# A change to a kernel

A Trainium2 kernel in Tile. Each change is traced through the code before it is run; then its result is given, and at the end why.

## The inputs

From the reference program:

~~~python
D_MODEL = 1024
BATCH = 1
SEQ = 1024
DEPTH = 1
GRID_W = 64
CTX_LEN = 256
SSD_EXPAND = 2
D_INNER = SSD_EXPAND * D_MODEL
SSD_HEADDIM = 64
SSD_HEADS = D_INNER // SSD_HEADDIM
SSD_GROUPS = 4
SSD_STATE = 128
SSD_CONV = 5
SSD_CHUNK = 128
D_BC = SSD_GROUPS * SSD_STATE
D_XBC = D_INNER + 2 * D_BC
POOL_WINDOWS = (2, 4, 8, 16)
POOL_WIDTH = D_MODEL
POOL_GROUPS = len(POOL_WINDOWS)
POOL_GROUP_DIM = POOL_WIDTH // POOL_GROUPS
IN_SPLITS = (D_INNER, D_INNER + D_XBC, D_INNER + D_XBC + 2 * SSD_HEADS,
             D_INNER + D_XBC + 2 * SSD_HEADS + POOL_WIDTH)
IN_COLS = IN_SPLITS[-1] + 2 * D_MODEL
MOE_GROUPS = 4
MOE_EXPERTS_PER_GROUP = 8
MOE_EXPERTS = MOE_GROUPS * MOE_EXPERTS_PER_GROUP
MOE_TOP_K = 2
D_EXPERT = 512
MOE_BLOCK = 256
DEEPNORM_ALPHA = (2.0 * DEPTH) ** 0.25
DEEPNORM_BETA = (8.0 * DEPTH) ** -0.25
NORM_EPS = 1e-5
kernel_name = 'hybrid_ssd_pool_hmoe_prefix_dit'
~~~

The reference program's inputs, by name, type and shape:

~~~text
x: float32 [1, 1024, 1024]
c: float32 [1, 1024]
ctx: float32 [1, 256, 1024]
c_ctx: float32 [1024]
w_ada: float32 [1, 1024, 6144]
b_ada: float32 [1, 6144]
w_in: float32 [1, 1024, 8256]
b_gate: float32 [1, 2048]
conv_w: float32 [1, 5, 3072]
conv_b: float32 [1, 3072]
dt_bias: float32 [1, 2, 32]
a_log: float32 [1, 2, 32]
d_skip: float32 [1, 32]
ssd_norm_g: float32 [1, 2048]
pool_w: float32 [1, 4, 256, 256]
pool_scale: float32 [1, 1024]
w_branch_a: float32 [1, 2048, 1024]
w_branch_b: float32 [1, 1024, 1024]
w_out: float32 [1, 1024, 1024]
ln1_g: float32 [1, 1024]
ln1_b: float32 [1, 1024]
ln2_g: float32 [1, 1024]
ln2_b: float32 [1, 1024]
w_router_group: float32 [1, 1024, 4]
b_router_group: float32 [1, 4]
w_router_expert: float32 [1, 4, 1024, 8]
b_router_expert: float32 [1, 4, 8]
w_expert_gate: float32 [1, 32, 1024, 512]
w_expert_up: float32 [1, 32, 1024, 512]
w_expert_down: float32 [1, 32, 512, 1024]
~~~

## The kernel

This version passes the check below. Parts that the changes do not touch are left out, as marked.

~~~python
import math
from contextlib import ExitStack
import numpy as np
import concourse.bacc as bacc
import concourse.bass as bass
import concourse.tile as tile
from concourse import mybir
from concourse.bass_utils import run_bass_kernel_spmd
F32 = mybir.dt.float32
F32R = mybir.dt.float32r
I32 = mybir.dt.int32
AF = mybir.ActivationFunctionType
OP = mybir.AluOpType
AX = mybir.AxisListType
PSUM = bass.MemoryType.PSUM
DRAM = bass.MemoryType.DRAM
P = 128
D = 1024
KD = D // P
L = 1024
LC = 256
NT = L // P
NCT = LC // P
GW = 64
GR = L // GW
DI = 2048
NH = 32
NU = DI // P
NG = 4
UPG = NU // NG
# ... lines 31 to 38 left out
NEG_BIG = -1.0e30
FIXED = (29, 30, 31)
FIX_CAP = 32
FIX_BASE = {e: i * FIX_CAP for i, e in enumerate(FIXED)}
NR = NE - len(FIXED)
N256, N192, N128, N64, N32 = 1, 4, 8, 12, 4
assert N256 + N192 + N128 + N64 + N32 == NR
# ... lines 46 to 50 left out
def _plan():
    row0 = ROW0
    r = 0
    kinds = {"D": [], "E": [], "S": [], "P": [], "Q": []}
    while r < NR:
        ne = max(1, P // CAPS[r])
        n = -(-CAPS[r] // P)
        k = "D" if CAPS[r] == 256 else "E" if CAPS[r] == 192 else {1: "S", 2: "P", 4: "Q"}[ne]
        kinds[k].append((r, row0, n, ne, k == "E"))
        row0 += n * P
        r += ne
    for c in SEQ:
        ORDER.append(kinds[c].pop(0))
    assert not any(kinds.values())
    return row0
NSTAT = _plan()
NOV = 24
NBLK = NSTAT // P + NOV
NXE = 4
RCT_N = 352
SLOT = 2048
NSA, NSB = 2, 14
NSP = 5
# ... lines 74 to 81 stand in the diff
BP_LOW = [(9, "l"), (9, "h"), (8, "l"), (8, "h"), (7, "l"), (7, "h"), (6, "l")]
BP_MID = [(i, m) for i in range(4) for m in "hl"]
BP_HIGH = [(6, "h"), (5, "l"), (5, "h"), (4, "l"), (4, "h")]
NBW = 2
LAG = 5
XE_AT = 14
NL = 3
N_GA = (14, 15)
ZDV = (1, 2)
SSD_DB = 2
WO_B, WO_A = (3, 7), (2, 5)
POOL_SEQ = (2, 3, 6, 7, 4, 5, 0, 1)
TAIL_P, TAIL_G = (2, 4, 5, 6), (0, 1, 2, 3, 4, 5, 6)
HP = 300
PS_BUFS = {"mm": 4, "tr": 1, "st": 1, "py": 2}
SM_C = 0
# ... lines 98 to 101 left out
SM_DS = SM_G + 16
SM_BG = SM_DS + 16
SM_PS = SM_BG + 16
# ... lines 105 to 107 left out
C_ID, C_PRE, C_SUF, C_SSUF, C_SPRE, C_ONE = range(6)
def emit(tc, ins, out, dbg=None, stop=99):
    nc = tc.nc
    es = ExitStack()
    with es:
        _emit(tc, nc, es, ins, out, dbg or (lambda *a: None), stop)
def bcast_rows(ap2d, n=P):
    return bass.AP(tensor=ap2d.tensor, offset=ap2d.offset, ap=[[0, n]] + [list(x) for x in ap2d.ap])
def _emit(tc, nc, es, ins, out, dbg, stop):
    V, S, G, T, Q = nc.vector, nc.scalar, nc.gpsimd, nc.tensor, nc.sync
    def pool(name, bufs=1, side=None):
        return tc.tile_pool(name=name, bufs=bufs, side=side, reuse_waits="tile")
    const = es.enter_context(tc.tile_pool(name="const", bufs=1))
    dram = es.enter_context(tc.tile_pool(name="dram", bufs=1, space=DRAM))
    psum = es.enter_context(tc.tile_pool(name="psum", bufs=1, space=PSUM))
    def bank(tag, dtype=F32):
        return psum.tile([P, 512], dtype, name=tag, bufs=PS_BUFS[tag])
    def quad(tag):
        return bank(tag).rearrange("p (a b) -> p a b", a=4)
    sm = const.tile([P, SM_N], F32, name="sm")
    Q.dma_start(sm, ins["sm"])
    cst = const.tile([P, 6, P], F32, name="cst")
    ident = cst[:, C_ID, :]
    ones = cst[:, C_ONE, :]
    eps_c = const.tile([P, 1], F32, name="eps_c")
    G.memset(eps_c, EPS)
    def smc(i, n=1):
        return sm[:, i:i + n]
    sr_d = dram.tile([64, L], F32, name="sr_d")
    yz_d = dram.tile([NU, P, L], F32, name="yz_d")
    yp_d = dram.tile([KD, P, L], F32, name="yp_d")
    mod_d = dram.tile([1, 4 * D], F32, name="mod_d")
    r0_d = dram.tile([L, D], F32, name="r0_d")
    h2_d = dram.tile([L, D], F32, name="h2_d")
    y2_d = dram.tile([2 * L, D], F32, name="y2_d")
    ga_d = dram.tile([2 * KD, P, L], F32, name="ga_d")
    def split(hi, lo, src, dve=False):
        if dve:
            V.tensor_copy(hi, src)
        else:
            S.activation(hi, src, AF.Copy)
        V.tensor_sub(lo, src, hi.bitcast(F32))
    def mm3(ps, lh, ll, rh, rl, start, stop, **kw):
        T.matmul(ps, lh, rh, start=start, stop=False, **kw)
        T.matmul(ps, lh, rl, start=False, stop=False, **kw)
        return T.matmul(ps, ll, rh, start=False, stop=stop, **kw)
# ... lines 154 to 159 stand in the diff
    hl = hpool.tile([P, KD, L], F32R, name="hl")
    ch = hpool.tile([P, KD, LC], F32R, name="ch")
    cl = hpool.tile([P, KD, LC], F32R, name="cl")
    tmx = hpool.tile([P, 2, NT, 64], F32, name="tmx")
    gst = hpool.tile([P, NT, 64], F32, name="gst")
    wtc = hpool.tile([P, NCT, 64], F32, name="wtc")
    cs = hpool.tile([P, KD, 32], F32, name="cs")
    wpool = mx.enter_context(pool("wpool"))
    def load_block(src):
        raw = wpool.tile([P, KD, P], F32, name="wraw", bufs=NWR)
        Q.dma_start(raw.rearrange("p k c -> p (k c)"), src)
        hi = wpool.tile([P, KD, P], F32R, name="whi", bufs=2)
        lo = wpool.tile([P, KD, P], F32R, name="wlo", bufs=2)
        with tc.high_priority(offset=HP):
            split(hi, lo, raw)
        return hi, lo
    w_blk = ins["w_blk"]
    def block_mm(hi, lo):
        res = []
        for q in range(2):
            ps = bank("mm")
            for k in range(KD):
                mm3(ps, hi[:, k, :], lo[:, k, :], hh[:, k, q * 512:(q + 1) * 512],
                    hl[:, k, q * 512:(q + 1) * 512], k == 0, k == KD - 1)
            res.append(ps)
        return res
    def block_mm_ctx(hi, lo):
        ps = bank("mm")
        for k in range(KD):
            mm3(ps[:, :LC], hi[:, k, :], lo[:, k, :], ch[:, k, :], cl[:, k, :], k == 0, k == KD - 1)
        return ps
    def ada_mm(ps, wa, k, n, start, stop):
        for q in range(n):
            T.matmul(ps[32 * q:32 * q + 32], cs[:, k, :], wa[:, q * 512:(q + 1) * 512], start=start, stop=stop)
    p1x = ExitStack()
    p1 = p1x.enter_context(pool("p1"))
    def t8(shape, name, dtype=F32):
        return p1.tile([P] + shape, dtype, name=name, tag="b8", bufs=NB8)
    def t5(shape, name, dtype=F32):
        return p1.tile([P] + shape, dtype, name=name, tag="b5", bufs=NB5)
    def t4(shape, name, dtype=F32):
        return p1.tile([P] + shape, dtype, name=name, tag="b4", bufs=NB4)
    def t2(shape, name, dtype=F32):
# ... lines 203 to 208 stand in the diff
        Q.dma_start(wa, ins["w_ada"][k * P:(k + 1) * P, 0:2 * D])
        if k == 0:
            Q.dma_start(cst, ins["cst"])
        ada_mm(pada, wa, k, 4, k == 0, k == KD - 1)
    hi, lo = load_block(ins["w_dt"])
    xts = []
    for t in range(NT + NCT):
        xt = (t5 if t in T5_XT else t4)([D], "xt")
        src = ins["x"][t * P:(t + 1) * P] if t < NT else ins["ctx"][(t - NT) * P:(t - NT + 1) * P]
        Q.dma_start(xt, src)
        xts.append(xt)
    mrow = t2([512], "mrow")
    V.tensor_copy(mrow, pada)
    mod = p1.tile([P, 4, 4, 2], F32, name="mod")
    pt = quad("tr")
    for i in range(4):
        T.transpose(pt[:, i], mrow[:, i * P:(i + 1) * P], ident)
    V.tensor_tensor(mod, pt.rearrange("p i (q r) -> p q i r", r=32)[:, :, :, 0:2],
                    smc(SM_BADA, 16).rearrange("p (q i) -> p q i", q=4).unsqueeze(3).to_broadcast([P, 4, 4, 2]),
# ... lines 228 to 230 left out
    dbg("mod", mod)
    V.tensor_scalar(smc(SM_CW, 24 * (KCONV + 1)), smc(SM_CW, 24 * (KCONV + 1)), 0.5, None, op0=OP.mult)
    V.tensor_scalar(smc(SM_BG, 24), smc(SM_BG, 24), 0.5, None, op0=OP.mult)
    LT = L + LC
    NTT = NT + NCT
    nh = [0]
    def to_h(grp, k):
        j, dh, dl, o = (0, hh, hl, grp[0] * P) if grp[0] < NT else (1, ch, cl, 0)
        w = len(grp) * P
        pt = quad("mm")
        for i, t in enumerate(grp):
            T.transpose(pt[:, i, :], xts[t][:, k * P:(k + 1) * P], ident)
        hf = t2([512], "hf")
        pv = pt.rearrange("p a b -> p (a b)")[:, :w]
        if nh[0] % 3 == 2:
            S.activation(hf[:, :w], pv, AF.Identity, scale=mod[:, 8 + k, j:j + 1], bias=mod[:, k, j:j + 1])
        else:
            V.tensor_scalar(hf[:, :w], pv, mod[:, 8 + k, j:j + 1], mod[:, k, j:j + 1], op0=OP.mult, op1=OP.add)
        S.activation(dh[:, k, o:o + w], hf[:, :w], AF.Copy)
        (V if nh[0] % 3 == 1 else G).tensor_tensor(dl[:, k, o:o + w], hf[:, :w], dh[:, k, o:o + w].bitcast(F32),
                                                   op=OP.subtract)
        nh[0] += 1
    pd = [bank("py"), bank("py"), bank("st")]
# ... lines 254 to 256 left out
    for q in range(2):
        for k in range(KD):
            mm3(pd[q], hi[:, k, :], lo[:, k, :], hh[:, k, q * 512:(q + 1) * 512], hl[:, k, q * 512:(q + 1) * 512],
                k == 0, k == KD - 1)
            to_h(grps[q + 1], k)
    for k in range(KD):
        mm3(pd[2][:, :LC], hi[:, k, :], lo[:, k, :], ch[:, k, :], cl[:, k, :], k == 0, k == KD - 1)
    dbg("hh", hh.bitcast(F32)); dbg("hl", hl.bitcast(F32))
    dbg("ch", ch.bitcast(F32)); dbg("cl", cl.bitcast(F32))
    xr = t5([LT], "xr")
    for q, ps in enumerate(pd):
        w = 512 if q < 2 else LC
        S.activation(xr[:, q * 512:q * 512 + w], ps[:, :w], AF.Identity, bias=smc(SM_DTB))
    def dt_chain():
        neg_a = p1.tile([P, 1], F32, name="neg_a")
        S.activation(neg_a, smc(SM_AL), AF.Exp)
# ... lines 273 to 275 left out
        S.activation(u, u, AF.Exp, scale=-1.0)
        w1 = t5([LT], "w1")
        V.tensor_scalar(w1, u, 1.0, None, op0=OP.add)
# ... lines 279 to 282 left out
        V.tensor_tensor(u, u, w1, op=OP.mult)
        V.tensor_tensor(ln, ln, u, op=OP.subtract)
        V.scalar_tensor_tensor(ln, xr, 0.0, ln, op0=OP.max, op1=OP.add)
# ... lines 286 to 308 left out
        def sums(which, ctx=False):
            ps = bank("st").rearrange("p (c h) -> p c h", h=64)
            for dr in range(2):
                sl = slice(dr * 32, dr * 32 + 32)
# ... lines 313 to 324 left out
        ps = sums((C_SSUF, C_SPRE), ctx=True)
        V.tensor_tensor(wtc, tm[:, NT:, 64:], ps[:, 0:NCT], op=OP.add)
        S.activation(wtc, wtc, AF.Exp)
        ps = sums((C_PRE, C_SUF))
        V.tensor_tensor(tmx[:, 0], tm[:, 0:NT, 64:], ps, op=OP.subtract)
        ps = sums((C_SSUF, C_SPRE))
        V.tensor_tensor(tmx[:, 1], tm[:, 0:NT, 64:], ps, op=OP.add)
        S.activation(tmx[:, 1], tmx[:, 1], AF.Exp)
        ps = sums((C_ONE, C_ONE))
        S.activation(gst[:, :, 0:32], ps[:, :, 0:32], AF.Exp)
        for c in range(NT):
            S.activation(gst[:, c, 32:], ps[:, NT - 1 - c, 32:], AF.Exp)
    dts = {}
    invs = {}
    def pool_block(b, ps):
# ... lines 340 to 343 left out
        if b % 2 == 0:
            invs[g] = t4([L], "inv")
            Q.dma_start(invs[g], bcast_rows(ins["inv"][g]))
        inv = invs[g]
        G.memset(ub[:, 0:hw], 0.0)
        G.memset(ub[:, hw + GR:hw + GR + hw], 0.0)
        for q in range(2):
            S.activation(ub[:, hw + 8 * q:hw + 8 * q + 8].rearrange("p r w -> p (r w)"), ps[q], AF.Copy)
        a = ub
        n = GR + kw
        st = 1
        while 2 * st < kw:
            n -= st
            bb = t8([GR + 16, GW], "us")
            G.tensor_tensor(bb[:, 0:n], a[:, 0:n], a[:, st:st + n], op=OP.add)
            a = bb
            st *= 2
        uc = t5([GR, GW + 16], "uc")
        G.memset(uc[:, :, 0:hw], 0.0)
        G.memset(uc[:, :, hw + GW:hw + GW + hw], 0.0)
        (G if kw <= 4 else V).tensor_tensor(uc[:, :, hw:hw + GW], a[:, 0:GR], a[:, st:st + GR], op=OP.add)
        a = uc
        n = GW + kw
        st = 1
        while st < kw:
            n -= st
            bb = t5([GR, GW + 16], "ud")
            V.tensor_tensor(bb[:, :, 0:n], a[:, :, 0:n], a[:, :, st:st + n], op=OP.add)
            a = bb
            st *= 2
        df = t4([L], "df")
# ... lines 375 to 377 left out
        dh = t4([L], "dh", F32R)
        dl = t4([L], "dl", F32R)
        split(dh, dl, df)
        dts[b] = (dh, dl)
    def pool_mix(g):
        raw = t2([2, 256], "pwr")
        Q.dma_start(raw, ins["pool_w"][g].rearrange("(k p) d -> p k d", p=P))
        phi = t2([2, 256], "phi", F32R)
        plo = t2([2, 256], "plo", F32R)
        split(phi, plo, raw)
        for m in range(2):
            for q in range(2):
                pq = bank("py")
                sl = slice(q * 512, q * 512 + 512)
                for k in range(2):
                    xh, xl = dts[2 * g + k]
                    mm3(pq, phi[:, k, m * P:(m + 1) * P], plo[:, k, m * P:(m + 1) * P], xh[:, sl],
                        xl[:, sl], k == 0, k == 1)
# ... lines 396 to 401 stand in the diff
            pool_mix(POOL_SEQ[n - 1] // 2)
# ... lines 403 to 408 stand in the diff
        mx.close()
# ... lines 410 to 416 stand in the diff
        x0 = CO if ctx else 0
        n = x0 + L
        raw = sp.tile([P, CO + L + 4], F32, name="craw", bufs=1)
        G.memset(raw[:, 0:2], 0.0)
# ... lines 421 to 594 stand in the diff
    if stop <= 3:
        return
    kept = es.enter_context(pool("kept"))
    wk = kept.tile([P, 2, NT], F32, name="wk")
    xidx = kept.tile([P, NBLK], I32, name="xidx")
    yidx = kept.tile([P, NBLK], I32, name="yidx")
    xfix = kept.tile([P, 1], I32, name="xfix")
    tab = kept.tile([1, 64 + 1], I32, name="tab")
    m5 = kept.tile([P, D], F32, name="m5")
    def row(pool_, src, name, tag=None):
        t = pool_.tile([P, D], F32, name=name, tag=tag or name, bufs=1)
        Q.dma_start(t, bcast_rows(src))
        return t
    mg = ExitStack()
    mpool = mg.enter_context(pool("mpool"))
    NQ = 2
    TQ = L // NQ
# ... lines 612 to 614 left out
    m2 = mpool.tile([P, D], F32, name="m2")
    def load_wo(n, k0, k1, new):
        sl = slice(n * 512, (n + 1) * 512)
        for k in range(k0, k1, 2):
            raw = new().rearrange("p k c -> p (k c)").rearrange("p (k c) -> p k c", k=2)
            Q.dma_start(raw, ins["w_out"][k * P:(k + 2) * P, sl].rearrange("(k p) c -> p k c", p=P))
            G.tensor_tensor(raw, raw, m2[:, sl].unsqueeze(1).to_broadcast([P, 2, 512]), op=OP.mult)
            split(woh[n][:, k:k + 2], wol[n][:, k:k + 2], raw)
    with pool("b_sb", side="right") as bp:
        zt = {}
        for i, m in BP_LOW:
            zt[i, m] = bp.tile([P, 2, TQ], F32R, name="z%s%d" % (m, i))
        zraws = [bp.tile([P, 2, TQ], F32, name="zraw%d" % i) for i in range(2)]
        braws = [bp.tile([P, KD, P], F32, name="braw%d" % i) for i in range(NBRAW)]
        for i, m in BP_MID + BP_HIGH:
            zt[i, m] = bp.tile([P, 2, TQ], F32R, name="z%s%d" % (m, i))
        def ring(tiles):
            tiles.append(tiles.pop(0))
            return tiles[-1]
        def wpair(src):
            raw = ring(braws)
            Q.dma_start(raw.rearrange("p k c -> p (k c)"), src)
            hi = bp.tile([P, KD, P], F32R, name="bhi", bufs=NBW)
            lo = bp.tile([P, KD, P], F32R, name="blo", bufs=NBW)
# ... lines 639 to 644 stand in the diff
            zs = {}
            def load_z(src, u0, key):
                raw = ring(zraws)
                ld = Q.dma_start(raw, src[u0:u0 + 2, :, sl].rearrange("u p t -> p u t"))
                i = nz[0] % NZ
                nz[0] += 1
                zh, zl = zt[i, "h"], zt[i, "l"]
                split(zh, zl, raw, nz[0] in ZDV)
                zs[key + u0 // 2] = (zh, zl)
                return ld
            def products(ps, src, n0, nk):
                hi, lo = wpair(src)
                for k in range(KD):
                    zh, zl = zs[(n0 + k) // 2]
                    last = mm3(ps, hi[:, k, :], lo[:, k, :], zh[:, k % 2], zl[:, k % 2],
                               n0 % NU + k == 0, n0 % NU + k == nk - 1)
                return last
            def gates(db):
                gt = bp.tile([P, TQ], F32, name="gt", bufs=2)
                Q.dma_start(gt, ga_d[db, :, sl])
                return gt
            for u0 in range(0, KD, 2):
                load_z(yp_d, u0, NU // 2)
            for db in range(KD):
                pb = bank("mm")
                last = products(pb, ins["wb_blk"][db], NU, KD)
                gt = gates(KD + db)
# ... lines 672 to 682 stand in the diff
                        T.matmul(ps, ones, ssq[:, sl], start=True, stop=True)
                    V.tensor_scalar(ssq[:, sl], ps, 4.0 / DI, 16.0 * EPS, op0=OP.mult, op1=OP.add)
                    S.activation(ssq[:, sl], ssq[:, sl], AF.Sqrt)
                    V.reciprocal(ssq[:, sl], ssq[:, sl])
                if q == NQ - 1 and db in WO_B:
                    load_wo(0, 2 * WO_B.index(db), 2 * WO_B.index(db) + 2, lambda: ring(braws))
# ... lines 689 to 695 stand in the diff
                V.tensor_tensor(ms[q][:, db], ms[q][:, db], gt, op=OP.add)
                if q == NQ - 1 and db in WO_A:
                    k = 2 * (len(WO_B) + WO_A.index(db))
                    load_wo(0, k, k + 2, lambda: ring(braws))
    kp.close()
    def stats(pool_, r):
        st = pool_.tile([P, 2, V.BN_STATS_DIM], F32, name="bst", bufs=2)
        for n in range(2):
            V.bn_stats(st[:, n], r[n])
        ag = pool_.tile([P, V.BN_AGGR_DIM], F32, name="bag", bufs=2)
        V.bn_aggr(ag, st)
        rs = pool_.tile([P, 1], F32, name="brs", bufs=2)
        S.activation(rs, ag[:, 1:2], AF.Sqrt, bias=eps_c)
        V.reciprocal(rs, rs)
        return ag, rs
    ewa = es.enter_context(pool("ewa", side="right"))
    rg = ExitStack()
    gp = rg.enter_context(pool("gp", side="right"))
    r0g = row(gp, ins["ln"][0], "r0g")
    r0b = row(gp, ins["ln"][1], "r0b")
    lgt = gp.tile([P, NT, 36], F32, name="lgt")
    G2 = row(gp, mod_d[0, 2 * D:3 * D], "G2")
    B2 = row(gp, mod_d[0, D:2 * D], "B2")
    mhl = [[gp.tile([P, KD, P], F32R, name=n) for n in ("mh0", "ml0")]]
    ct = gp.tile([P, RCT_N], F32, name="rct")
    Q.dma_start(ct, ins["rct"])
    wr = gp.tile([P, KD, 36], F32, name="wr")
    Q.dma_start(wr, ins["w_r"].rearrange("(k p) e -> p k e", p=P))
    br = gp.tile([P, 36], F32, name="br")
    Q.dma_start(br, bcast_rows(ins["b_r"][0]))
# ... lines 726 to 731 left out
    G.memset(bsum[:, 0], 0.0)
    pos = bank("tr")[:, 0:NT * NE].rearrange("p (t e) -> p t e", e=NE)
    NF = len(FIXED)
    assert FIXED == tuple(range(NE - NF, NE)) and NF * FIX_CAP <= P
    pidf = bank("mm")[:, 0:4]
    ohhf = gp.tile([P, NT, 2, 4], F32R, name="ohhf")
    G.memset(ohhf.bitcast(F32), 0.0)
    def b2(a, n):
        return a.unsqueeze(2).to_broadcast([a.shape[0], a.shape[1], n])
    def b1_(a, n):
        return a.unsqueeze(1).to_broadcast([a.shape[0], n, a.shape[1]])
    def choose(t):
        def tl(shape, name):
            return gp.tile([P] + shape, F32, name=name, bufs=2)
        def first(src, vmax, iota, name):
            w = tl([src.shape[1]], name)
            V.scalar_tensor_tensor(w, src, vmax, iota, op0=OP.is_lt, op1=OP.add)
# ... lines 749 to 755 left out
        V.tensor_reduce(gmax, lg, axis=AX.X, op=OP.max)
        gi = first(lg, gmax, io4, "g")
        msk = tl([4], "msk")
        V.tensor_scalar(msk, io4, gi, NEG_BIG, op0=OP.not_equal, op1=OP.mult)
        lem = tl([NE], "lem")
        V.tensor_tensor(lem.rearrange("p (g e) -> p g e", g=4), le.rearrange("p (g e) -> p g e", g=4),
                        msk.unsqueeze(2).to_broadcast([P, 4, 8]), op=OP.add)
        V.tensor_reduce(v1, lem, axis=AX.X, op=OP.max)
        i1 = first(lem, v1, io32, "e1")
        V.tensor_scalar(o1, io32, i1, None, op0=OP.is_equal)
        V.scalar_tensor_tensor(lem, o1, 3.0 * NEG_BIG, lem, op0=OP.mult, op1=OP.add)
        V.tensor_reduce(v2, lem, axis=AX.X, op=OP.max)
        i2 = first(lem, v2, io32, "e2")
        A = gp.tile([P, NE], F32, name="A", bufs=LAG + 1)
        V.tensor_scalar(o2, io32, i2, None, op0=OP.is_equal)
        V.tensor_tensor(A, o1, o2, op=OP.add)
# ... lines 772 to 774 left out
    def place(t, A):
# ... lines 776 to 781 left out
        V.tensor_scalar(okf, pf, float(FIX_CAP), None, op0=OP.is_lt)
        pb = tl([NF], "pb")
        V.tensor_tensor(pb, pf, ct[:, 341:341 + NF], op=OP.add)
        of = tl([2, NF], "of")
# ... lines 786 to 790 left out
        V.tensor_reduce(lv, lp, axis=AX.X, op=OP.add)
        lo = lv[:, 0]
        V.tensor_copy(ohhf[:, t, :, 0], lv[:, 1])
        ohlf = gp.tile([P, 2, P], F32R, name="ohlf", bufs=1)
        last = V.tensor_tensor(ohlf, b1_(iop, 2), b2(lo, P), op=OP.is_equal)
# ... lines 796 to 798 left out
    def weights():
        S.activation(ge, ge, AF.Exp)
        pg = kept.tile([P, NT], F32, name="pg")
        V.tensor_reduce(pg, ge, axis=AX.X, op=OP.add)
# ... lines 803 to 809 left out
    with pool("o_sb") as op_:
# ... lines 811 to 813 left out
        b1 = op_.tile([P, D], F32, name="b1", tag="hx", bufs=2)
        V.tensor_scalar(G2, G2, 1.0, None, op0=OP.add)
        V.tensor_tensor(b1, r0b, G2, op=OP.mult)
        V.tensor_tensor(B2, B2, b1, op=OP.add)
        V.tensor_tensor(G2, G2, r0g, op=OP.mult)
# ... lines 819 to 821 left out
        for kk in range(2):
# ... lines 823 to 830 left out
        for kk in range(2):
# ... lines 832 to 840 left out
        V.tensor_scalar(r0g, r0g, ALPHA, None, op0=OP.mult)
        V.tensor_scalar(r0b, r0b, ALPHA, None, op0=OP.mult)
        def begin(t):
# ... lines 844 to 846 left out
            if t == 1:
                mhl.append([op_.tile([P, KD, P], F32R, name=n) for n in ("mh1", "ml1")])
            if t == 2 and NL == 3:
                mhl.append([op_.tile([P, KD, P], F32R, name=n, tag="wor", bufs=2) for n in ("mh2", "ml2")])
# ... lines 851 to 854 left out
        def wout(r, mh, ml, n, hi_first=False):
            sl = slice(n * 512, (n + 1) * 512)
# ... lines 857 to 935 left out
    PER = SLOT // 512
    NSTEP = 2 * KD + 2 * KE
    def load_w(evs):
        ne = len(evs)
        kc = PER // ne
        res = []
        for i0 in range(0, NSTEP, kc):
            w = wslot([ne, kc, 512])
            f = slice(i0 % PER * 512, (i0 % PER + kc) * 512)
            for i, ev in enumerate(evs):
                if isinstance(ev, int):
                    src = ins["w_e"][ev, i0 // PER, :, f]
                else:
                    src = ins["w_e"][bass.ds(ev, 1), i0 // PER, :, f].rearrange("a p f -> p (a f)")
                dst = w[:, i].rearrange("p k f -> p (k f)")
# ... lines 951 to 972 left out
    with pool("gq", side="right") as gq:
# ... lines 974 to 986 left out
        for w, src in late:
# ... lines 988 to 991 left out
        pc = bank("st")
# ... lines 993 to 1000 left out
        V.tensor_scalar(kr, kr, kc, None, op0=OP.is_gt)
        rk = tl([1], "rk", NE)
        V.tensor_reduce(rk, kr, axis=AX.X, op=OP.add)
        V.scalar_tensor_tensor(rk, fixed, 64.0, rk, op0=OP.mult, op1=OP.add)
# ... lines 1005 to 1014 left out
        V.tensor_tensor(rem, cc, cap, op=OP.subtract)
# ... lines 1016 to 1018 left out
        V.tensor_reduce(nb, nbx, axis=AX.X, op=OP.add)
# ... lines 1020 to 1029 left out
        T.matmul(rows, ones[e32], dg, start=True, stop=True)
# ... lines 1031 to 1036 left out
        V.tensor_tensor(sl_, sl_, pos, op=OP.add)
        V.tensor_tensor(o12, o12, sl_.unsqueeze(1).to_broadcast([P, 2, NT, NE]), op=OP.mult)
# ... lines 1039 to 1061 left out
        V.tensor_tensor(ovs, ovs, nb, op=OP.add)
        V.scalar_tensor_tensor(oh[:, 1], ct[e32, 0:NE], ovs, oh[:, 1], op0=OP.is_lt, op1=OP.mult)
        pt = bank("py")[0:1, 0:65]
# ... lines 1065 to 1073 left out
    for n, shape, bufs in (("ey", [D], 2), ("eh", [DE], 1), ("ehh", [4, P], 2), ("ehl", [4, P], 2), ("xh", [KD, P], 2),
                           ("xl", [KD, P], 2)):
        ep.tile([P] + shape, F32, name=n, bufs=bufs)
    def split_w(w, i):
        hi = ep.tile([P, 512], F32R, name="sh", bufs=NSP)
        lo = ep.tile([P, 512], F32R, name="sl", bufs=NSP)
        S.activation(hi, w, AF.Copy)
        V.tensor_tensor(lo, w, hi.bitcast(F32), op=OP.subtract)
        return hi, lo
    scat = []
    def block(idx, w, ne, W=P):
        exact = ne > 1
        R = ne * W
        H = P // 2
        xs = []
# ... lines 1089 to 1106 left out
        def product(pss, s0, ls, nk):
            tiles, kc = w
            for k in range(nk):
# ... lines 1110 to 1114 left out
                else:
                    hi, lo = split_w(wt[:, 0], k)
# ... lines 1117 to 1132 left out
        hs = []
        for pg, pu, y, (_, _, half) in zip(*pgu, ys, idx):
            h = ep.tile([P, DE], F32, name="eh", bufs=1)
            n = H if half else R
            if half:
                pg, pu = folded(y[0:H, 0:512], pg), folded(y[0:H, 512:], pu)
# ... lines 1139 to 1152 left out
        for n in range(2):
            pss = [bank("py") for _ in idx]
            product(pss, 2 * KD + n * KE, hs, KE)
            sl = slice(n * 512, (n + 1) * 512)
# ... lines 1157 to 1188 left out
    pys = {}
# ... lines 1190 to 1210 left out
    pys = {}
    for i, t in enumerate(TAIL_P):
        pys[t] = [bank(b) for b in (("mm", "mm"), ("mm", "mm"), ("py", "py"), ("tr", "st"))[i]]
# ... lines 1214 to 1216 left out
    for t in range(NT):
        x1 = r0t[t]
        y = ys[t]
        if t in TAIL_P:
            i = TAIL_P.index(t)
            src = pys[t]
# ... lines 1223 to 1226 left out
        else:
            for k in range(2):
                V.scalar_tensor_tensor(x1, y[:, k], wk[:, k, t:t + 1], x1, op0=OP.mult, op1=OP.add)
            src = [x1[:, 0:512], x1[:, 512:]]
# ... lines 1231 to 1239 left out
def layouts(x, c, ctx, c_ctx, w_ada, b_ada, w_in, b_gate, conv_w, conv_b, dt_bias, a_log, d_skip,
# ... lines 1241 to 1262 left out
    cst = np.stack([j == i, j <= i, j >= i, j > i, j < i, j >= 0 * i], axis=1).astype(f)
# ... lines 1264 to 1277 left out
    key = np.where(isfix, NEG_BIG, 31 - e)
# ... lines 1279 to 1295 left out
    def blocks(m, kt):
# ... lines 1297 to 1332 left out
~~~

## The check

Each version is built for the chip and then run in the instruction-level simulator with its race detector on. The run must end, and the outputs must be finite and agree with the reference within bounds. A version can fail by a data race, a semaphore race, a deadlock, NaN or inf, wrong values, a read of memory that it has not written, or a refusal by the build. The simulator fills memory that was never written with NaN and refuses most reads of bytes that still belong to an earlier tile. Tile gives a tile its slot at its first write; tiles of one tag take their slots in the order in which the code first writes them, while other ready work may be reordered; a deadlock over slots is found when the kernel is built.

## Change 1, to the kernel above

~~~diff
--- before.py
+++ after.py
@@ -74,8 +74,11 @@
 NB8, NB5, NB4, NB2 = 4, 5, 6, 5
 T5_XT = (2, 3, 4, 5)
 NWR = 1
-NCTB, NBTOK, NST, NRB, NK2 = 1, 1, 2, 2, 9
-GSH = 2
+NRB, NES, NK2 = 2, 6, 6
+AT_OLD = {"ctx": 2, "x0": 4, "x1": 6, "cst": 9, "s0": 14, "s1": 20, "s2": 26, "s3": 30}
+AT_NEW = {"bt": 8, "b0": 10, "b1": 12, "ctx": 14, "x0": 16, "x1": 18, "cst": 21, "s0": 25, "s1": 29, "s2": 33, "s3": 37,
+          "c0": 40, "c1": 43}
+G_POOL, G_TAIL = 6, 2
 NZ = 10
 NRR = 4
 NBRAW = 3
@@ -154,6 +157,7 @@
     kp = ExitStack()
     keep = kp.enter_context(pool("keep", side="right"))
     ssq = keep.tile([P, L], F32, name="ssq")
+    csk = keep.tile([P, KD], F32, name="csk")
     mx = ExitStack()
     hpool = mx.enter_context(pool("hpool"))
     hh = hpool.tile([P, KD, L], F32R, name="hh")
@@ -203,6 +207,7 @@
         return p1.tile([P] + shape, dtype, name=name, tag="b2", bufs=NB2)
     G.memset(cs, 0.0)
     S.activation(cs[:, :, 0:2], smc(SM_C, 16).rearrange("p (k c) -> p k c", c=2), AF.Silu)
+    V.tensor_copy(csk, cs[:, :, 0])
     pada = bank("py")
     for k in range(KD):
         wa = t8([2 * D], "wa")
@@ -396,6 +401,13 @@
                 yf = t2([512], "yf")
                 S.activation(yf, pq, AF.Copy, scale=smc(SM_PS + 2 * g + m))
                 Q.dma_start(yp_d[2 * g + m, :, sl], yf)
+    def gate(b, new):
+        hi, lo = load_block(w_blk[48 + b])
+        pg = block_mm(hi, lo)
+        for q in range(2):
+            gg = new([512], "gg")
+            S.activation(gg, pg[q], AF.Tanh, bias=smc(SM_BG + b), scale=0.5)
+            (Q if b < NU - G_TAIL else G).dma_start(ga_d[b, :, q * 512:(q + 1) * 512], gg)
     for n, b in enumerate(POOL_SEQ):
         ps = block_mm(*load_block(w_blk[40 + b]))
         if n and n % 2 == 0:
@@ -403,6 +415,8 @@
         pool_block(b, ps)
         if n == 0:
             dt_chain()
+        if n < G_POOL:
+            gate(n, t2)
     pool_mix(POOL_SEQ[-1] // 2)
     p1x.close()
     if stop <= 2:
@@ -410,7 +424,10 @@
         return
     spx = ExitStack()
     sp = spx.enter_context(pool("sp"))
+    order = ExitStack()
+    order.enter_context(tc.manual_schedule(engines={T.engine, Q.engine}))
     CO = LC + 4
+    gv = gst.rearrange("p c (d h) -> p c d h", d=2)
     def k2(shape, name, dtype=F32):
         return sp.tile([P] + shape, dtype, name=name, tag="k2", bufs=NK2)
     def conv(ps_list, b, name, ctx):
@@ -421,174 +438,242 @@
         G.memset(raw[:, n + 2:n + 4], 0.0)
         if ctx:
             G.memset(raw[:, LC + 2:LC + 6], 0.0)
-            S.activation(raw[:, 2:2 + LC], ps_list[2][:, :LC], AF.Copy)
         for q in range(2):
             S.activation(raw[:, x0 + 2 + q * 512:x0 + 514 + q * 512], ps_list[q], AF.Copy)
+        if ctx:
+            S.activation(raw[:, 2:2 + LC], ps_list[2][:, :LC], AF.Copy)
         o = sp.tile([P, CO + L if ctx else L], F32, name=name, tag={"bT": "xs"}.get(name, name),
-                    bufs={"xT": 2, "bT": 1, "cT": NCTB}[name])
+                    bufs=2 if name == "xT" else 1)
         S.activation(o, raw[:, 0:n], AF.Identity, scale=smc(SM_CW + b * KCONV), bias=smc(SM_CB + b))
         for j in range(1, KCONV):
             V.scalar_tensor_tensor(o, raw[:, j:j + n], smc(SM_CW + b * KCONV + j), o, op0=OP.mult, op1=OP.add)
         S.activation(raw[:, 0:n], o, AF.Tanh)
         V.scalar_tensor_tensor(o, raw[:, 0:n], 1.0, o, op0=OP.add, op1=OP.mult)
         return o
-    macc = [None]
-    def mod_rows(i):
-        s, k = i // KD, i % KD
-        if k == 0:
-            macc[0] = sp.tile([P, 512], F32, name="macc")
-            G.memset(macc[0], 0.0)
-            for q in range(4):
-                Q.dma_start(macc[0][32 * q:32 * q + 1], ins["b_ada_r"][:, (4 * s + q) * 512:(4 * s + q + 1) * 512])
-        ps = bank("tr")
-        for h in range(2):
-            wr = sp.tile([P, 1024], F32, name="wr", bufs=1)
-            c0 = 2 * D + s * 2048 + h * 1024
-            Q.dma_start(wr, ins["w_ada"][k * P:(k + 1) * P, c0:c0 + 1024])
-            ada_mm(ps[64 * h:64 * h + 64], wr, k, 2, True, True)
-        V.tensor_tensor(macc[0], macc[0], ps, op=OP.add)
-        if k == KD - 1:
-            for q in range(4):
-                Q.dma_start(mod_d[:, (4 * s + q) * 512:(4 * s + q + 1) * 512], macc[0][32 * q:32 * q + 1])
-    GLAST = G
-    def gate(b):
-        hi, lo = load_block(w_blk[48 + b])
-        pg = block_mm(hi, lo)
-        for q in range(2):
+    n_in = NU - G_TAIL - G_POOL
+    gates_of = [[G_POOL + un // 2] if un % 2 == 0 and un // 2 < n_in else [] for un in range(NU)]
+    gates_of[NU - 1] = list(range(NU - G_TAIL, NU))
+    blocks = [16, 32, 36]
+    for un in range(NU):
+        blocks += [16 + un + 1] if un + 1 < NU else []
+        blocks += [un] + [48 + b for b in gates_of[un]]
+        blocks += [32 + un // UPG + 1, 36 + un // UPG + 1] if un % UPG == UPG - 1 and un + 1 < NU else []
+    loaded = [load_block(w_blk[blocks[0]])]
+    at = [0]
+    steps = {}
+    def trio():
+        for f in steps.pop(at[0], ()):
+            f()
+        at[0] += 1
+    def products(b, ctx=False):
+        assert blocks.pop(0) == b
+        hi, lo = loaded.pop()
+        if blocks:
+            loaded.append(load_block(w_blk[blocks[0]]))
+        res = []
+        for q in range(3 if ctx else 2):
+            ps = bank("mm")
+            for k in range(KD):
+                trio()
+                if q < 2:
+                    sl = slice(q * 512, (q + 1) * 512)
+                    mm3(ps, hi[:, k, :], lo[:, k, :], hh[:, k, sl], hl[:, k, sl], k == 0, k == KD - 1)
+                else:
+                    mm3(ps[:, :LC], hi[:, k, :], lo[:, k, :], ch[:, k, :], cl[:, k, :], k == 0, k == KD - 1)
+            res.append(ps)
+        return res
+    def gate_in(b):
+        for q, ps in enumerate(products(48 + b)):
             gg = k2([512], "gg")
-            S.activation(gg, pg[q], AF.Tanh, bias=smc(SM_BG + b), scale=0.5)
-            (Q if b < NU - GSH else GLAST).dma_start(ga_d[b, :, q * 512:(q + 1) * 512], gg)
-    def group(g):
-        hi, lo = load_block(w_blk[32 + g])
-        bT = conv(block_mm(hi, lo) + [block_mm_ctx(hi, lo)], 16 + g, "bT", True)
-        hi, lo = load_block(w_blk[36 + g])
-        cT = conv(block_mm(hi, lo), 20 + g, "cT", False)
-        bt = sp.tile([P, NCT, P], F32, name="bt", bufs=1)
-        pt = quad("tr")
-        for c in range(NCT):
-            T.transpose(pt[:, c, :], bT[:, c * P:(c + 1) * P], ident)
-        V.tensor_copy(bt, pt[:, 0:NCT])
-        btok = sp.tile([P, NT, P], F32, name="btok", bufs=NBTOK)
-        cb = sp.tile([P, NT, P], F32, name="cb", bufs=1)
-        for q in range(2):
-            pt = quad("tr")
-            for i in range(4):
-                sl = slice(CO + (4 * q + i) * P, CO + (4 * q + i + 1) * P)
-                T.transpose(pt[:, i, :], bT[:, sl], ident)
-            V.tensor_copy(btok[:, 4 * q:4 * q + 4], pt)
-            pc = quad("tr")
-            for i in range(4):
-                sl = slice((4 * q + i) * P, (4 * q + i + 1) * P)
-                sb = slice(CO + (4 * q + i) * P, CO + (4 * q + i + 1) * P)
-                T.matmul(pc[:, i, :], bT[:, sb], cT[:, sl], start=True, stop=True)
-            V.tensor_copy(cb[:, 4 * q:4 * q + 4], pc)
-        return bt, btok, cb, cT
+            S.activation(gg, ps, AF.Tanh, bias=smc(SM_BG + b), scale=0.5)
+            stores.append((ga_d[b, :, q * 512:(q + 1) * 512], gg))
+    stores = []
+    def flush():
+        for dst, src in stores:
+            Q.dma_start(dst, src)
+        stores.clear()
     def x_block(u):
-        hi, lo = load_block(w_blk[16 + u])
-        return conv(block_mm(hi, lo) + [block_mm_ctx(hi, lo)], u, "xT", True)
-    gv = gst.rearrange("p c (d h) -> p c d h", d=2)
-    xTs = [x_block(0)]
+        return conv(products(16 + u, True), u, "xT", True)
+    def group_blocks(g):
+        return conv(products(32 + g, True), 16 + g, "bT", True), conv(products(36 + g), 20 + g, "cT", False)
+    xT_next = x_block(0)
+    bT, cT = group_blocks(0)
     for un in range(NU):
         g = un // UPG
-        if un % UPG == 0:
-            bt, btok, cb, cT = group(g)
-        xT = xTs.pop(0)
-        if un == 0:
-            dbg("xT0", xT[:, CO:])
-        st = sp.tile([P, NT, 2, P], F32, name="st", bufs=NST)
-        pt = quad("tr")
-        for c in range(NCT):
-            T.transpose(pt[:, c, :], xT[:, c * P:(c + 1) * P], ident)
-        cxs = k2([NCT, 2, P], "cxs")
-        for dr in range(2):
-            V.tensor_tensor(cxs[:, :, dr, :].rearrange("p c (h e) -> p c h e", h=2),
-                            pt[:, 0:NCT].rearrange("p c (h e) -> p c h e", h=2),
-                            wtc[:, :, dr * 32 + 2 * un:dr * 32 + 2 * un + 2].unsqueeze(3).to_broadcast(
-                                [P, NCT, 2, 64]), op=OP.mult)
-        pst = bank("st")[:, 0:256]
-        for c in range(NCT):
-            T.matmul(pst, bt[:, c, :], cxs[:, c].rearrange("p d e -> p (d e)"), start=(c == 0), stop=(c == NCT - 1))
-        S.activation(st[:, 0].rearrange("p d e -> p (d e)"), pst, AF.Copy)
-        xtok = sp.tile([P, NT, P], F32, name="xtok", bufs=2)
-        for q in range(2):
+        first = un % UPG == 0
+        xT = xT_next
+        when = AT_NEW if first else AT_OLD
+        at[0] = 0
+        todo = {}
+        def step(key, f):
+            todo.setdefault(when.get(key, key), []).append(f)
+        if first:
+            bt = sp.tile([P, NCT, P], F32, name="bt", bufs=1)
+            btok = sp.tile([P, NT, P], F32, name="btok", bufs=1)
+            cb = sp.tile([P, NT, P], F32, name="cb", bufs=1)
+            def bt_ctx():
+                pt = quad("tr")
+                for c in range(NCT):
+                    T.transpose(pt[:, c, :], bT[:, c * P:(c + 1) * P], ident)
+                V.tensor_copy(bt, pt[:, 0:NCT])
+            def b_tok(q):
+                pt = quad("py")
+                for i in range(4):
+                    T.transpose(pt[:, i, :], bT[:, CO + (4 * q + i) * P:CO + (4 * q + i + 1) * P], ident)
+                V.tensor_copy(btok[:, 4 * q:4 * q + 4], pt)
+            def c_b(q):
+                pc = quad("py")
+                for i in range(4):
+                    sl = slice((4 * q + i) * P, (4 * q + i + 1) * P)
+                    sb = slice(CO + (4 * q + i) * P, CO + (4 * q + i + 1) * P)
+                    T.matmul(pc[:, i, :], bT[:, sb], cT[:, sl], start=True, stop=True)
+                V.tensor_copy(cb[:, 4 * q:4 * q + 4], pc)
+            step("bt", bt_ctx)
+            for q in range(2):
+                step("b%d" % q, lambda q=q: b_tok(q))
+                step("c%d" % q, lambda q=q: c_b(q))
+        st = sp.tile([P, NT, 2, P], F32, name="st", bufs=1)
+        xtok = sp.tile([P, NT, P], F32, name="xtok", bufs=1)
+        own = {}
+        def x_ctx():
+            pt = quad("st")
+            for c in range(NCT):
+                T.transpose(pt[:, c, :], xT[:, c * P:(c + 1) * P], ident)
+            cxs = own["cxs"] = k2([NCT, 2, P], "cxs")
+            for dr in range(2):
+                V.tensor_tensor(cxs[:, :, dr, :].rearrange("p c (h e) -> p c h e", h=2),
+                                pt[:, 0:NCT].rearrange("p c (h e) -> p c h e", h=2),
+                                wtc[:, :, dr * 32 + 2 * un:dr * 32 + 2 * un + 2].unsqueeze(3).to_broadcast(
+                                    [P, NCT, 2, 64]), op=OP.mult)
+        def x_tok(q):
             pt = quad("tr")
             for i in range(4):
                 T.transpose(pt[:, i, :], xT[:, CO + (4 * q + i) * P:CO + (4 * q + i + 1) * P], ident)
             S.activation(xtok[:, 4 * q:4 * q + 4], pt, AF.Copy)
-        xs = sp.tile([P, 2, NT, P], F32, name="xs", bufs=1)
-        for dr in range(2):
-            V.tensor_tensor(xs[:, dr].rearrange("p c (h e) -> p c h e", h=2),
-                            xtok.rearrange("p c (h e) -> p c h e", h=2),
-                            tmx[:, 1, :, dr * 32 + 2 * un:dr * 32 + 2 * un + 2].unsqueeze(3).to_broadcast(
-                                [P, NT, 2, 64]), op=OP.mult)
-        for s in range(NT - 1):
-            pst = bank("st")[:, 0:256].rearrange("p (d e) -> p d e", d=2)
+            if q:
+                xs = own["xs"] = sp.tile([P, 2, NT, P], F32, name="xs", bufs=1)
+                for dr in range(2):
+                    V.tensor_tensor(xs[:, dr].rearrange("p c (h e) -> p c h e", h=2),
+                                    xtok.rearrange("p c (h e) -> p c h e", h=2),
+                                    tmx[:, 1, :, dr * 32 + 2 * un:dr * 32 + 2 * un + 2].unsqueeze(3).to_broadcast(
+                                        [P, NT, 2, 64]), op=OP.mult)
+        def c_state():
+            pst = bank("st")[:, 0:256]
+            for c in range(NCT):
+                T.matmul(pst, bt[:, c, :], own["cxs"][:, c].rearrange("p d e -> p (d e)"), start=(c == 0),
+                         stop=(c == NCT - 1))
+            S.activation(st[:, 0].rearrange("p d e -> p (d e)"), pst, AF.Copy)
+        def scan(n):
+            pst = bank("tr" if n % 2 == 0 else "st").rearrange("p (s d e) -> p s d e", s=2, d=2)
+            xs = own["xs"]
+            ss = [s for s in (2 * n, 2 * n + 1) if s < NT - 1]
+            for s in ss:
+                for dr in range(2):
+                    c = s if dr == 0 else NT - 1 - s
+                    T.matmul(pst[:, s % 2, dr, :], btok[:, c, :], xs[:, dr, c, :], start=True, stop=True)
+            for s in ss:
+                sv = st[:, s].rearrange("p d (h e) -> p d h e", h=2)
+                nv = st[:, s + 1].rearrange("p d (h e) -> p d h e", h=2)
+                with tc.high_priority(offset=HP):
+                    G.tensor_tensor(nv, sv, gv[:, s, :, 2 * un:2 * un + 2].unsqueeze(3).to_broadcast([P, 2, 2, 64]),
+                                    op=OP.mult)
+                    V.tensor_tensor(st[:, s + 1], st[:, s + 1], pst[:, s % 2], op=OP.add)
+        step("ctx", x_ctx)
+        for q in range(2):
+            step("x%d" % q, lambda q=q: x_tok(q))
+        step("cst", c_state)
+        for n in range(4):
+            step("s%d" % n, lambda n=n: scan(n))
+        ess = [None] * 4
+        def factors(n):
+            rb = sp.tile([P, 2, 2, 256], F32, name="rb", bufs=NRB)
             for dr in range(2):
-                c = s if dr == 0 else NT - 1 - s
-                T.matmul(pst[:, dr, :], btok[:, c, :], xs[:, dr, c, :], start=True, stop=True)
-            sv = st[:, s].rearrange("p d (h e) -> p d h e", h=2)
-            nv = st[:, s + 1].rearrange("p d (h e) -> p d h e", h=2)
-            G.tensor_tensor(nv, sv, gv[:, s, :, 2 * un:2 * un + 2].unsqueeze(3).to_broadcast([P, 2, 2, 64]),
-                            op=OP.mult)
-            V.tensor_tensor(st[:, s + 1], st[:, s + 1], pst, op=OP.add)
-        if un >= GSH:
-            gate(un - GSH)
-        mod_rows(un)
-        hi, lo = load_block(w_blk[un])
-        pz = block_mm(hi, lo)
+                src = sr_d[dr * 32 + 2 * un:dr * 32 + 2 * un + 2, n * 256:n * 256 + 256]
+                Q.dma_start(rb[:, dr], bcast_rows(src))
+            for dr, sg in ((0, 1), (1, -1)):
+                rv = rb[:, dr].rearrange("p h (i c) -> p h i c", i=2)
+                G.affine_select(rv, rv, pattern=[[0, 2], [0, 2], [sg, P]], base=0, channel_multiplier=-sg,
+                                compare_op=OP.is_ge, fill=NEG_BIG)
+            for ih in range(2):
+                for dr in range(2):
+                    for h in range(2):
+                        hd = dr * 32 + 2 * un + h
+                        e = rb[:, dr, h, ih * P:(ih + 1) * P]
+                        S.activation(e, e, AF.Exp, bias=tmx[:, 0, 2 * n + ih, hd:hd + 1])
+            ess[n] = sp.tile([P, 2, 2, P], F32, name="es", bufs=NES)
+            V.tensor_tensor(ess[n], rb[:, 0].rearrange("p h (i c) -> p h i c", i=2),
+                            rb[:, 1].rearrange("p h (i c) -> p h i c", i=2), op=OP.add)
+        def weigh(n):
+            V.tensor_tensor(ess[n], ess[n], cb[:, 2 * n:2 * n + 2].unsqueeze(1).to_broadcast([P, 2, 2, P]), op=OP.mult)
+        for n in range(4):
+            step(1 + 8 * n, lambda n=n: factors(n))
+            step(44 + n if first else 3 + 8 * n, lambda n=n: weigh(n))
+        Fs = [None] * 2
+        def decays(q):
+            F = Fs[q] = sp.tile([P, 2, 512], F32, name="F", bufs=2)
+            for h in range(2):
+                r = sr_d[2 * un + h:2 * un + h + 1, q * 512:q * 512 + 512]
+                Q.dma_start(F[64 * h:64 * h + 64], bass.AP(tensor=r.tensor, offset=r.offset,
+                                                           ap=[[0, 64], [32 * L, 2], [1, 512]]))
+            S.activation(F, F, AF.Exp)
+        for q in range(2):
+            step(22 + 6 * q, lambda q=q: decays(q))
+        step(15, flush)
+        for key in sorted(todo):
+            steps[key] = todo[key]
         if un + 1 < NU:
-            xTs.append(x_block(un + 1))
+            xT_next = x_block(un + 1)
+        szs = []
+        for ps in products(un):
+            sz = k2([512], "sz")
+            S.activation(sz, ps, AF.Tanh, scale=0.5)
+            V.scalar_tensor_tensor(sz, sz, 1.0, ps, op0=OP.add, op1=OP.mult)
+            szs.append(sz)
+        for b in gates_of[un]:
+            gate_in(b)
+        while steps:
+            trio()
+        pys = []
+        for q in range(2):
+            F = Fs[q]
+            raw = [quad("mm"), quad("mm")]
+            for i in reversed(range(4)):
+                c = 4 * q + i
+                for dr in range(2):
+                    T.matmul(raw[dr][:, i, :], st[:, c if dr == 0 else NT - 1 - c, dr, :],
+                             cT[:, c * P:(c + 1) * P], start=True, stop=True)
+            with tc.high_priority(offset=HP):
+                for dr in range(2):
+                    V.tensor_tensor(F[:, dr], raw[dr].rearrange("p a b -> p (a b)"), F[:, dr], op=OP.mult)
+            G.tensor_tensor(F[:, 0], F[:, 0], F[:, 1], op=OP.add)
         for q in range(2):
             py = quad("py")
-            for hf in range(2):
-                rb = sp.tile([P, 2, 2, 256], F32, name="rb", bufs=NRB)
-                for dr in range(2):
-                    src = sr_d[dr * 32 + 2 * un:dr * 32 + 2 * un + 2, q * 512 + hf * 256:q * 512 + hf * 256 + 256]
-                    Q.dma_start(rb[:, dr], bcast_rows(src))
-                for ih in range(2):
-                    i = 2 * hf + ih
-                    c = 4 * q + i
-                    sl = slice(c * P, c * P + P)
-                    rv = rb[:, :, :, ih * P:(ih + 1) * P]
-                    e = k2([2, 2, P], "e")
-                    G.affine_select(e[:, 0], rv[:, 0], pattern=[[0, 2], [1, P]], base=0, channel_multiplier=-1,
-                                    compare_op=OP.is_ge, fill=NEG_BIG)
-                    G.affine_select(e[:, 1], rv[:, 1], pattern=[[0, 2], [-1, P]], base=0, channel_multiplier=1,
-                                    compare_op=OP.is_ge, fill=NEG_BIG)
-                    for dr in range(2):
-                        for h in range(2):
-                            hd = dr * 32 + 2 * un + h
-                            S.activation(e[:, dr, h], e[:, dr, h], AF.Exp, bias=tmx[:, 0, c, hd:hd + 1])
-                    V.tensor_tensor(e[:, 0], e[:, 0], e[:, 1], op=OP.add)
-                    V.tensor_tensor(e[:, 0], e[:, 0], cb[:, c:c + 1, :].to_broadcast([P, 2, P]), op=OP.mult)
-                    ce = k2([2, 2, P], "ce")
-                    S.activation(ce, rv, AF.Exp)
-                    cev = ce.rearrange("p d h e -> p (d h) e")
-                    V.tensor_tensor(cev, cev, cT[:, sl].unsqueeze(1).to_broadcast([P, 4, P]), op=OP.mult)
-                    for h in range(2):
-                        hs = slice(64 * h, 64 * h + 64)
-                        T.matmul(py[hs, i, :], xtok[:, c, hs], e[:, 0, h, :], start=True, stop=False)
-                        T.matmul(py[hs, i, :], st[:, c, 0, hs], ce[:, 0, h, :], start=False, stop=False)
-                        T.matmul(py[hs, i, :], st[:, NT - 1 - c, 1, hs], ce[:, 1, h, :], start=False, stop=True)
-            sl = slice(q * 512, q * 512 + 512)
-            y = k2([512], "y")
+            for i in reversed(range(4)):
+                c = 4 * q + i
+                for h in range(2):
+                    hs = slice(64 * h, 64 * h + 64)
+                    T.matmul(py[hs, i, :], xtok[:, c, hs], ess[c // 2][:, h, c % 2, :], start=True, stop=True)
+            pys.append(py)
+        for q in range(2):
+            sq = slice(q * 512, q * 512 + 512)
+            y, sz = Fs[q][:, 1], szs[q]
             V.scalar_tensor_tensor(y, xT[:, CO + q * 512:CO + q * 512 + 512], smc(SM_DS + un),
-                                   py.rearrange("p a b -> p (a b)"), op0=OP.mult, op1=OP.add)
+                                   pys[q].rearrange("p a b -> p (a b)"), op0=OP.mult, op1=OP.add)
+            V.tensor_tensor(y, y, Fs[q][:, 0], op=OP.add)
             if un in (0, 5):
                 dbg("y%d_%d" % (un, q), y)
-            sz = k2([512], "sz")
-            S.activation(sz, pz[q], AF.Tanh, scale=0.5)
-            V.scalar_tensor_tensor(sz, sz, 1.0, pz[q], op0=OP.add, op1=OP.mult)
             V.tensor_tensor(y, y, sz, op=OP.mult)
             S.activation(sz, y, AF.Square)
             if un == 0:
-                G.tensor_copy(ssq[:, sl], sz)
+                G.tensor_copy(ssq[:, sq], sz)
             else:
-                G.tensor_tensor(ssq[:, sl], ssq[:, sl], sz, op=OP.add)
+                V.tensor_tensor(ssq[:, sq], ssq[:, sq], sz, op=OP.add)
             S.activation(y, y, AF.Copy, scale=smc(SM_G + un))
-            Q.dma_start(yz_d[un, :, sl], y)
-    for b in range(NU - GSH, NU):
-        gate(b)
+            stores.append((yz_d[un, :, sq], y))
+        if un % UPG == UPG - 1 and un + 1 < NU:
+            bT, cT = group_blocks(g + 1)
+    flush()
+    order.close()
     dbg("ssq", ssq)
     spx.close()
     mx.close()
@@ -639,6 +724,26 @@
             with tc.high_priority(offset=HP):
                 split(hi, lo, raw)
             return hi, lo
+        accs = {}
+        def mod_rows(n):
+            acc = accs[n] = bp.tile([P, 512], F32, name="macc", bufs=1)
+            G.memset(acc, 0.0)
+            Q.dma_start(acc[0:1], ins["b_ada_r"][:, n * 512:(n + 1) * 512])
+            for k in range(KD):
+                w = bp.tile([P, 512], F32, name="wmr", bufs=2)
+                Q.dma_start(w, ins["w_ada"][k * P:(k + 1) * P, 2 * D + n * 512:2 * D + (n + 1) * 512])
+                V.scalar_tensor_tensor(acc, w, csk[:, k:k + 1], acc, op0=OP.mult, op1=OP.add)
+        def mod_sum(n, last):
+            acc = accs.pop(n)
+            ps = bank("st")
+            with tc.issue_after(last.ins):
+                T.matmul(ps, ones, acc, start=True, stop=True)
+            c, h = n // 2, slice(n % 2 * 512, n % 2 * 512 + 512)
+            if c in (0, 3):
+                S.activation((m2 if c == 0 else m5)[:, h], ps, AF.Copy)
+            else:
+                S.activation(acc[0:1], ps[0:1], AF.Copy)
+                Q.dma_start(mod_d[:, n * 512:(n + 1) * 512], acc[0:1])
         nz = [0]
         for q in range(NQ):
             sl = slice(q * TQ, (q + 1) * TQ)
@@ -672,11 +777,11 @@
                 V.scalar_tensor_tensor(ms[q][:, db], gt, 1.0, pb, op0=OP.add, op1=OP.mult)
                 if db in (0, KD - 1):
                     for u0 in range(0, 2 * NZ - KD, 2) if db == 0 else range(2 * NZ - KD, NU, 2):
-                        ld = load_z(yz_d, u0, 0)
-                        if q == 0 and u0 == 0:
-                            with tc.issue_after(ld.ins):
-                                for t, c in ((m2, 0), (m5, 3)):
-                                    Q.dma_start(t, bcast_rows(mod_d[0, c * D:(c + 1) * D]))
+                        load_z(yz_d, u0, 0)
+                if q == 0:
+                    if db:
+                        mod_sum(db - 1, last)
+                    mod_rows(db)
                 if db == SSD_DB:
                     ps = bank("tr")
                     with tc.issue_after(last.ins):
@@ -689,7 +794,9 @@
             for db in range(KD):
                 pa = bank("mm")
                 for kk in range(2):
-                    products(pa, ins["wa_blk"][db, :, kk * D:(kk + 1) * D], kk * KD, NU)
+                    last = products(pa, ins["wa_blk"][db, :, kk * D:(kk + 1) * D], kk * KD, NU)
+                if q == 0 and db == 0:
+                    mod_sum(KD - 1, last)
                 gt = gates(db)
                 V.scalar_tensor_tensor(gt, gt, 1.0, pa, op0=OP.add, op1=OP.mult)
                 G.tensor_tensor(gt, gt, ssq[:, sl], op=OP.mult)
~~~

### Trace

1. The hunks in order:
- Constants: NCTB, NBTOK, NST and GSH go. NES=6, NK2=6, AT_OLD/AT_NEW and G_POOL/G_TAIL come.
- `csk` in `keep`, [P,8], copied from `cs`.
- `gate(b, new)` in the p1 phase, for n<6, with tag b2 and two "mm" banks.
- `order`: a manual schedule for the `T` and `Q` engines around the SSD loop.
- `conv`: the context copy moves, and cT gets bufs 1.
- SSD loop: block prefetch in `products`, work cut into `steps` fired by `trio()`, tiles bt/btok/cb/st/xtok/xs/es/rb/F, and banks mm 4, tr 1, st 1, py 2.
- Stores are deferred to `flush`.
- `b_sb`: `mod_rows` and `mod_sum`, tiles macc and wmr, bank "st". m2 and m5 come straight from PSUM.

2. `csk`: `V.tensor_copy(csk, cs[:, :, 0])` follows the Silu that writes columns 0:2. `keep` closes only at `kp.close()`, after `b_sb`, so the later readers are covered.

3. Gate coverage. n=0..5 writes b=0..5. `n_in` = 16-2-6 = 8, so un = 0,2,..,14 takes b = 6..13, and un=15 takes 14 and 15. All 16 rows of `ga_d` are written before `gates(...)` reads them.

4. Does the `blocks` list match the calls? Start: 16, 32, 36 = `x_block(0)`, then `group_blocks(0)`. un=0: 17, 0, 54. un=3: 20, 3, 33, 37. un=15: 15, 62, 63. The assertion `blocks.pop(0) == b` holds throughout.

5. Number of `trio()` calls. un=0: 24 (block 17) + 16 (block 0) + 16 (gate) = 56, beyond key 47. An odd un: 24+16 = 40, beyond key 30. un=15: 16+32 = 48. `while steps: trio()` covers any remainder. During `group_blocks` the dictionary is empty.

6. Weight slots. Block n+1 is loaded at the start of products n. whi/wlo have 2 slots, and the split of n+1 reuses the slot of n-1, whose matmuls stand earlier in T order. `wraw` has one slot, released by the split of n. No cycle here.

7. Tags k2 and F. un=0 makes cxs, sz, sz, gg, gg; un=1 makes cxs, then `flush` at step 15 stores the old gg, then sz, sz. un=15 makes 7 k2 tiles against NK2=6, and the seventh needs un=15's cxs, whose reader `c_state` runs at step 9 on T, before the gates. F has two slots: the previous unit's y is stored at step 15 and `decays` comes at 22 and 28. Both orders run forward.

8. Tag "xs". In `conv`: `tag={"bT": "xs"}.get(name, name), bufs=2 if name == "xT" else 1`. bT therefore lies in tag "xs" with one slot. In `x_tok(1)`: `xs = own["xs"] = sp.tile([P, 2, NT, P], F32, name="xs", bufs=1)`. Its default tag is "xs", in the same pool `sp`, so it is the same single slot. xs takes 8192 bytes and bT 5136, so the slot can hold only one of them at a time.
Question: is bT dead when xs is first written?

9. Readers of bT in a unit with `first` true (un=0, 4, 8, 12), by AT_NEW:
- `bt_ctx` at step 8;
- `b_tok(0)`, `b_tok(1)` at 10 and 12;
- `c_b(0)` at 40 and `c_b(1)` at 43: `T.matmul(pc[:, i, :], bT[:, sb], cT[:, sl], ...)`.
xs is first written at "x1", step 18, by `V.tensor_tensor(xs[:, dr]...)`. That write needs the slot, and the slot is free only when the last reader of bT, `c_b(1)` at step 43, has run.

10. Could the scheduler simply run `c_b` early? Its operands bT and cT are ready from `group_blocks(0)`, so free reordering would permit it. The change, however, opens `tc.manual_schedule(engines={T.engine, Q.engine})`, and T keeps the order in which the code issues. On T, `scan(0)` stands at step 25: `T.matmul(pst[:, s % 2, dr, :], btok[:, c, :], xs[:, dr, c, :], ...)`. It reads xs, so it waits for the V write, which waits for bT's release, which waits for the T matmuls of steps 40 and 43, behind `scan(0)` on the same engine. The cycle: `scan(0)` → xs write → release of bT → `c_b` → `scan(0)`.

11. Does anything break the cycle? The tag's bufs is 1 at both calls. `step("c%d" % q, ...)` looks up "c0" in `when`, which is AT_NEW for un=0, giving 40; un=0 offers 56 trio positions, so step 25 does precede 40. The old code ran all the bT matmuls inside `group(g)`, before the xs of its first unit, so the same sharing was sound there. It is met already at un=0 and involves no data or timing.

12. The remaining step banks. `b_tok` and `c_b` take "py" and are copied out by V at once. `x_ctx`, `c_state` and the odd scans share "st"; `x_tok` and `scan` alternate "tr" and "st". Each evacuation depends on earlier work. `ess` takes 4 of 6 slots per unit, and the previous unit's readers stand earlier on T. At un=0, `weigh` at 44..47 waits for `cb` from 40 and 43, so it sits behind the same block.

13. `b_sb`. `mod_rows(n)` adds eight 128-row parts of `w_ada` with `csk`, and the bias goes on partition 0 only. A matmul with `ones` sums the partitions. n=0,1 → m2, n=6,7 → m5, n=2..5 → `mod_d` columns D:3D, which are what B2 and G2 read. macc has one slot; `mod_sum(db - 1)` comes before `mod_rows(db)`. The ones-product is a single start/stop group of 512 fp32, one 2 KiB bank, as the Trainium skill's PSUM page requires.

14. Space in `b_sb`. New: macc 2048 + wmr 4096 = 6144 bytes. `bp` comes to 81920+8192+12288+16384+4096+6144 = 129024. The mpool sizes are in lines left out, so the total cannot be formed.

15. Weighing. Values, gates and block order hold. The space total in `b_sb` stays open. The slot cycle on tag "xs" rests on printed lines alone, exists for every schedule allowed by the fixed T order, and should be met at un=0. Slot deadlocks are found when the kernel is built, so the forecast is that the build stops on one.

Verdict before the run: it deadlocks (chance of passing: 4 in 100).

### Result

The version deadlocked.

~~~text
DeadlockException: Deadlock detected!
Tile xs_2194 (needed by I-2195, InstTensorTensor from kernel.py::556) is waiting for a slot of tag 'xs' (without tag= or offset=, a tile's tag is its name) of pool 'sp' (bufs=1); all of that tag's slots are held by bT_1958.
Tile wraw_2489 (needed by I-2490, InstDMACopy from kernel.py::174) is waiting for a slot of tag 'wraw' (without tag= or offset=, a tile's tag is its name) of pool 'wpool' (bufs=1); all of that tag's slots are held by wraw_2355.
Tile whi_2357 (needed by I-2359, InstActivation from kernel.py::151) is waiting for a slot of tag 'whi' (without tag= or offset=, a tile's tag is its name) of pool 'wpool' (bufs=2); all of that tag's slots are held by whi_2042, whi_2240.
Tile craw_3044 (needed by I-3045, InstMemset from kernel.py::437) is waiting for a slot of tag 'craw' (without tag= or offset=, a tile's tag is its name) of pool 'sp' (bufs=1); all of that tag's slots are held by craw_2681.
If the tiles on a line above must be live at the same time, raise bufs= for their tag or give some of them another tag.
  line 1436, in kernel: with tile.TileContext(nc) as tc:
~~~

## Trying a fix

Step 10 found it. xs_2194 waits for the one slot of tag "xs", held by bT_1958; "c0" at 40 and "c1" at 43 follow "x1" at 18 and `scan(0)` at 25 on the ordered T. The repair must put both `c_b` calls before "x1"; a separate bT slot would cost 5152 bytes per partition.

~~~diff
--- before.py
+++ after.py
@@ -77,6 +77,6 @@
 NRB, NES, NK2 = 2, 6, 6
 AT_OLD = {"ctx": 2, "x0": 4, "x1": 6, "cst": 9, "s0": 14, "s1": 20, "s2": 26, "s3": 30}
-AT_NEW = {"bt": 8, "b0": 10, "b1": 12, "ctx": 14, "x0": 16, "x1": 18, "cst": 21, "s0": 25, "s1": 29, "s2": 33, "s3": 37,
-          "c0": 40, "c1": 43}
+AT_NEW = {"bt": 8, "b0": 10, "b1": 12, "ctx": 14, "c0": 15, "x0": 16, "c1": 17, "x1": 18, "cst": 21, "s0": 25,
+          "s1": 29, "s2": 33, "s3": 37}
 G_POOL, G_TAIL = 6, 2
 NZ = 10
~~~

At 15 and 17 the last readers of `bT` stand before the first write of `xs` at 18, so the slot passes forward in every group. `cT` comes from earlier products, and the "py" banks are evacuated without later T work. `weigh` stays at 44 to 47, after `cb`. No bytes are added. The remaining risk is a second fault that the build stop hid, such as a later wait. Chance of passing: 80 in 100.

The patched version passed the check.

The patched version passed, so the slot cycle is gone and the check found no second fault behind it; it was not run on a chip. The patch cures the fault: both `c_b` calls issue before "x1", and the shared slot and fixed order stay. It gives up the late places of `c_b`, 40 and 43. The sentence before the run that both calls must stand before "x1" is too strict: the xs write is on V, whose order is not fixed, so by the slot rule it is enough that they stand before `scan(0)` at 25, the first instruction on `T` that needs xs. That place was not tried. No other printed place needs mending.

## Why change 1 failed

One slot serves one tile until all its readers and writers have run; where an engine's order is fixed, the last reader must be issued before anything on that engine that needs the next tile. The slot rule comes from the message, the order from the `tc.manual_schedule` call. The kernel before the change shared the tag too, but `group(g)` issued every bT matmul before its unit's xs.

On a chip. The build stops while the instructions are being ordered, so no program exists and nothing reaches a chip.

The trace in hindsight. The forecast was right, by the real cause. Steps 8 to 11 decided it. That manual scheduling fixes the order on `T` was inferred from the call; the message fits it, and so does the pass of the patched version, which changed only places in that order.

Step 12 is false in "`x_tok` and `scan` alternate "tr" and "st"": `x_tok` takes `quad("tr")` for both q; only `scan` alternates.

Step 14 left the `b_sb` space open because mpool lines are left out. The patched version has the same `b_sb` code and builds, which settles it. It also passes the `mod_rows` and gate paths of steps 3 and 13.

To carry over. When a change fixes an engine's issue order and delays readers of a tile, check the tile's tag against its `bufs`: the last reader on that engine must be issued before any instruction on the same engine that needs, directly or through another engine, the tile that is to take over its slot.
